# A change to a kernel

A Trainium2 kernel in raw Bass. Each change is traced through the code before it is run; then its result is given, and at the end why.

## The inputs

From the reference program:

~~~python
D_MODEL = 1024
BATCH = 1
SEQ = 512
DEPTH = 2
GRID_W = 64
CTX_LEN = 256
N_MIXERS = 2
N_GLA_LAYERS = (DEPTH + 1) // 2
N_MLA_LAYERS = DEPTH // 2
EPS = 1e-6
GLA_HEADS = 4
GLA_DK = D_MODEL // 2 // GLA_HEADS
GLA_DV = D_MODEL // GLA_HEADS
GLA_GATE_RANK = 16
GLA_GATE_NORMALIZER = 16.0
GLA_CHUNK = 64
GLA_IN = 2 * GLA_HEADS * GLA_DK + 2 * GLA_HEADS * GLA_DV
MLA_HEADS = 8
MLA_NOPE = 128
MLA_ROPE = 64
MLA_QK = MLA_NOPE + MLA_ROPE
MLA_V = 128
MLA_Q_RANK = 384
MLA_KV_RANK = 256
MLA_DOWN = MLA_Q_RANK + MLA_KV_RANK + MLA_ROPE
ROPE_THETA = 10000.0
ROPE_FREQS = MLA_ROPE // 4
Q_BLOCK = 128
D_FF = 2816
CONV_W = 3
HEAD_DIM = 64
SWA_Q_HEADS = 8
SWA_KV_HEADS = 2
WINDOW = 128
BLOCK = 128
DIFF_HEADS = 4
DIFF_QK_DIM = 64
DIFF_V_DIM = 2 * DIFF_QK_DIM
D_FF_2 = ((8 * D_MODEL // 3 + 127) // 128) * 128
CONV_WIDTH = 3
NEG = -1e30
SWA_Q = SWA_Q_HEADS * HEAD_DIM
SWA_KV = SWA_KV_HEADS * HEAD_DIM
DIFF_Q = DIFF_HEADS * 2 * DIFF_QK_DIM
DIFF_V = DIFF_HEADS * DIFF_V_DIM
def setup_inputs(seed=0):
    out = dict(first_inputs(seed))
    for name, value in second_inputs(seed + 1).items():
        if name != "x":
            out[name + "_2"] = value
    return out
def setup_inputs(seed=0):
    import zlib
    import numpy as np
    out = dict(_drawn_inputs(seed))
    spreads = {}
    factors = {'gla_gate_b': 4.126,
     'gla_out_norm': 4.358,
     'mla_q_lora_norm': 8.0,
     'mla_kv_lora_norm': 3.168,
     'mla_q_norm': 8.0,
     'mla_k_norm': 8.0,
     'ffn_conv_b': 3.029,
     'qn_a_2': 8.0,
     'kn_a_2': 8.0,
     'sink_2': 8.0,
     'qn_b_2': 5.516,
     'kn_b_2': 5.922,
     'lk2_2': 4.175,
     'subln_2': 3.916,
     'g_ffn_2': 3.25,
     'conv_b_2': 4.673}
    for name, (base, spread) in spreads.items():
        noise = np.random.default_rng([zlib.crc32(name.encode()), seed]).standard_normal(out[name].shape)
        drawn = base * np.exp(spread * noise) if base else spread * noise
        out[name] = __import__('jax').numpy.asarray(drawn.astype(out[name].dtype))
    for name, factor in factors.items():
        out[name] = (out[name] * factor).astype(out[name].dtype)
    return out
~~~

## The kernel

This version passes the check below. Parts that the changes do not touch are left out, as marked.

~~~python
from contextlib import ExitStack
import numpy as np
import concourse.bass as bass
from concourse import mybir
F32 = mybir.dt.float32
F32R = mybir.dt.float32r
I32 = mybir.dt.int32
ALU = mybir.AluOpType
ACT = mybir.ActivationFunctionType
AX = mybir.AxisListType
P = 128
D = 1024
DT = D // P
NX, NC_ = 512, 256
NT = NX + NC_
SEG_X, SEG_C = (0, NX), (NX, NT)
ALL, ONLY_X = (SEG_X, SEG_C), (SEG_X,)
# ... lines 18 to 28 left out
LIFT = 20
SLOT = FH * P
ARENA = 32768
RING = 3 * SLOT
# ... lines 33 to 40 stand in the diff
C_ID, C_ONE, C_BLK, C_LAM, C_SEL, C_FIX = 0, 128, 256, 384, 390, 392
PC_COS, PC_SIN, PC_MASK = 128, 640, 1152
PC_SCAN, PC_FWD, PC_BWD = 0, 768, 896
PC = 1536
def constants():
    fix = np.zeros((P, C_FIX), np.float32)
    fix[:, C_ID:C_ID + P] = np.eye(P)
# ... lines 48 to 56 left out
    i = np.arange(P)
    gla = np.zeros((P, PC), np.float32)
    gla[:, PC_SCAN:PC_SCAN + NT] = (np.arange(NT) % CHUNK != 0)
    gla[:, PC_FWD:PC_FWD + P] = i[:, None] <= i[None, :]
    gla[:, PC_BWD:PC_BWD + P] = i[:, None] >= i[None, :]
    def rotary(angle):
        t = np.zeros((P, PC), np.float32)
        two = np.concatenate([angle, angle]).astype(np.float64)
        sign = np.where(i % 2 == 0, -1.0, 1.0)[:, None]
        t[:, PC_COS:PC_COS + NX] = np.cos(two)
        t[:, PC_SIN:PC_SIN + NX] = sign * np.sin(two)
        return t
    tok = np.arange(NX)
    f = np.arange(64)
    inv = (np.float32(10000.0) ** (-np.arange(16, dtype=np.float32) / np.float32(16))).astype(np.float32)
# ... lines 72 to 77 left out
    return np.concatenate([fix, gla, axial, plain], axis=1).astype(np.float32)
# ... lines 79 to 81 left out
class Counts:
    def __init__(self, sems):
        self.sems, self.n, self.passed = sems, {k: 0 for k in sems}, []
    def at(self, name, lag=0, on=None):
        v = self.n[name] - lag
        return (self.sems[on or name], v) if v > 0 else None
    def next(self, name, by=1):
        self.n[name] += by
        return self.at(name)
    def out(self, name, by=1):
        self.n[name] += by
        self.passed = [*self.passed[-1:], self.at(name)]
        return self.sems[name], by
    def before_last(self):
        return self.passed[0] if len(self.passed) == 2 else None
def columns(w, c, n=P):
    return w[:, c:c + n]
def two(w, c0, c1):
    return np.concatenate([w[:, c0:c0 + 64], w[:, c1:c1 + 64]], axis=1)
# ... lines 101 to 103 left out
def second_columns(w, m):
    return columns(w, m * P) if m == 5 or m > 13 else paired(columns(w, m * P), 32)
def apart(a, b):
    out = np.zeros((a.shape[0], P), np.float32)
    out[:, 0:16], out[:, 64:80] = a, b
    return out
def ffn_tiles(up, down):
    out = []
    for half in range(2):
        for i in range(FH):
            out += [(8, P, lambda g, c=part * FF + (half * FH + i) * P: columns(up(g), c)) for part in range(2)]
        out += [(FH, P, lambda g, r=half * FH * P, c=m * P: columns(down(g)[r:r + FH * P], c)) for m in range(8)]
    return out
def weight_tiles():
    t = [(8, P, lambda g: apart(g["gla_gate_w1"][0, 0], g["gla_gate_w1"][0, 1]))]
    t += [(8, P, lambda g, c=m * P: columns(g["gla_w_in"][0], c)) for m in range(24)]
    t += [(8, P, lambda g, c=m * P: columns(g["gla_w_out"][0], c)) for m in range(8)]
    t += ffn_tiles(lambda g: g["ffn_w_up"][0], lambda g: g["ffn_w_down"][0])
    t += [(8, P, lambda g, c=m * P: columns(g["mla_w_down"][0], c)) for m in range(5)]
# ... lines 123 to 129 stand in the diff
        t += [(8, P, lambda g, l=l, c=j * 64: paired(two(g["w_in_2"][l], c, c + 256), 32)) for j in range(4)]
        t += [(8, P, lambda g, l=l, m=m: second_columns(g["w_in_2"][l], m)) for m in range(4, 18)]
        for part in range(2):
# ... lines 133 to 138 stand in the diff
        return ADA_FIRST + b
    return 48 + n // 3 if n % 3 == 0 else 64 + n - n // 3 - 1
def paired_rows(w):
    return np.concatenate([w[a + 64 * j:a + 64 * j + 64] for j in range(4) for a in (0, 256)] + [w[512:]], axis=0)
# ... lines 143 to 145 left out
VECTORS = (
# ... lines 147 to 151 left out
    ("gate_one", 1, lambda g: np.isin(np.arange(P), (16, 80)).astype(np.float32)[None]),
    ("lift", 1, lambda g: np.full((1, P), LIFT * np.log(2.0), np.float32)),
# ... lines 154 to 171 left out
    ("sinks", 16, lambda g: np.repeat(g["sink_2"].reshape(2, 2, 4).transpose(0, 2, 1).reshape(-1, 1), P, axis=1)),
    ("zero", 1, lambda g: np.zeros((1, P), np.float32)),
)
N_VEC = sum(n for _, n, _ in VECTORS)
def twice(v):
    return np.concatenate([v, v], axis=1)
def both_gates(w, b):
    out = np.zeros((P, w.shape[2]), np.float32)
# ... lines 180 to 182 left out
def padded(v):
    return np.concatenate([v, np.zeros_like(v)], axis=1)
def laid_out(g):
    x = np.concatenate([g["x"][0], g["ctx"][0]], axis=0)
    return {
        "xt": np.ascontiguousarray(x.T.reshape(DT, P, NT).transpose(1, 0, 2).reshape(P, DT * NT)),
        "vectors": np.ascontiguousarray(np.concatenate([f(g) for _, _, f in VECTORS], axis=0).T),
        "ada_first": np.ascontiguousarray(g["w_ada"][0, :, 0:2048].reshape(DT, P, 2, DT, P).transpose(3, 1, 0, 2, 4).reshape(FIRST, P, 2048)),
        "ada": np.ascontiguousarray(g["w_ada"].reshape(2, 1024, 48, P).transpose(0, 2, 3, 1).reshape(ADA_STEPS, P, 1024)[[vector_rows(b) for b in range(ADA_STEPS - ADA_FIRST)]]),
        "c_rows": np.ascontiguousarray(np.broadcast_to(np.concatenate([g["c"].reshape(-1), g["c_ctx"].reshape(-1)]), (P, 2048))),
        "gate_w2": both_gates(g["gla_gate_w2"][0], g["gla_gate_b"][0]),
        "weights": np.concatenate([in_tile_order(f(g)) for _, _, f in weight_tiles()]),
        "const": constants(),
    }
def mla_specs(QN0, QR0, MK0, MV0):
    s = [dict(kind="norm", latent="q", k=3, dmas=2, segs=ONLY_X, half=True, dim=64, gain="qn_rope",
              dst=QR0 + j * NX, rope=QR0 + j * NX) for j in range(4)]
    s += [dict(kind="norm", latent="q", k=3, dmas=1, segs=ONLY_X, half=False, dim=P, gain="qn_nope",
# ... lines 201 to 207 stand in the diff
        return dict(kind="norm", k=8, dmas=dmas, segs=ONLY_X, half=True, dim=64, gain=gain, dst=dst, rope=dst)
    def turned(dst, pitch):
        return dict(kind="turn", k=8, dmas=1, segs=ONLY_X, dst=dst, pitch=pitch)
    s = [normed(QA0 + j * NX, "qn_a", 2) for j in range(4)]
# ... lines 212 to 216 left out
def build(nc, A, out):
    ctx = ExitStack()
    with ctx:
# ... lines 220 to 226 left out
        WL = sb("w_lo", [P, RING], F32R)
        WH = sb("w_hi", [P, RING], F32R)
# ... lines 229 to 255 left out
        for t, k in enumerate(ROWS):
            at = PLACE[-1] + ROWS[t - 1] * P if t else 0
            if not any(a <= t < b for a, b in PACKED):
# ... lines 259 to 264 left out
        PS = ctx.enter_context(nc.psum_tensor("psum", [P, 8, 512], F32))
# ... lines 266 to 273 left out
        def pieces(segs):
# ... lines 275 to 278 left out
            return ((0, HALF), (HALF, HALF)) if segs is ALL else ((0, NX),)
        def width(segs):
            return NT if segs is ALL else NX
        def lin_at(t, segs, slots, upper=0):
            if segs in (SHIFTED, SHIFTED_X) and slots == 4:
                return raw_tile(ALL if segs is SHIFTED else ONLY_X, t - FFN_T[segs is SHIFTED_X])
            if segs is SHIFTED or segs is SHIFTED_X:
                a = t % slots * 1024 + (128 if segs is SHIFTED else 256)
                return PSF[:, a:a + segs[0][1]]
# ... lines 288 to 295 stand in the diff
            return WH[:, PLACE[t]:PLACE[t] + ROWS[t] * P]
        def w_lo(t):
            return WL[:, PLACE[t]:PLACE[t] + ROWS[t] * P]
        def f_(start, size):
            return AF[:, start:start + size]
        def r_(start, size):
            return AR[:, start:start + size]
        def hi_of(nt):
            return lambda k, a=0, n=None: r_(k * nt + a, n or nt)
        def lo_of(nt):
            return lambda k, a=0, n=None: r_(8 * nt + k * nt + a, n or nt)
        ADA0 = 12288
        def ada_weights(k):
            return f_(ADA0 + k * 2048, 2048)
# ... lines 310 to 314 left out
        def ada_block(b):
            if b < MIX_BLOCKS:
                return f_(MIX0 + b % 4 * 1024, 1024)
            return ADA_IN[:, :] if b % 2 else f_(C_ROWS[1] + 2048, 1024)
        V0, W0, QK0, R0, W2_0, Z1_0 = 18432, 0, 12288, 24576, 30720, 31744
        def in_two(at, pitch, first, then):
            return lambda j: at + j * pitch if j < first else then + (j - first) * pitch
# ... lines 322 to 324 left out
        def raw_rows(at, c_at, shift_at, mod, gain):
            return dict(part=lambda k, lo, s: r_(at(k, lo) + (0 if s is SEG_X else c_at), seg_n(s)),
# ... lines 327 to 331 left out
        UP_ROWS = {ALL: raw_rows(lambda k, lo: RAW_WIDE(8 * lo + k), NX, NT, 48, 1),
                   ONLY_X: raw_rows(lambda k, lo: 22528 + (8 * lo + k) * 640, None, NX, 144, 3)}
        def later_rows(gain):
            return dict(part=lambda k, lo, s: r_(RAW0 + 8 * lo * NX + k * NX, NX), shift=None, gain=lambda k, s: gain(k))
        def raw_of(rows, lo):
            return lambda k, a, n: rows["row"](k, lo)(a, n)
        def wide_of(lo):
            return lambda k, a=0, n=NT: r_(NORMAL(8 * lo + k) + a, n)
        def raw_sum(segs):
            return pair(2) if segs is ALL else PS[:, 7, :]
        def raw_tile(segs, j):
            if segs is ALL:
                a = (FFN_T[0] + j + 2) % 4 * 1024 + 128
# ... lines 345 to 350 left out
        def up_at(t, segs):
            return lin_at(t, segs, 4, 4 if segs is ONLY_X and t < FFN_T[1] + 60 else 0)
        CN0, LC0, QN0, QR0, MK0, MV0, KPE0, PT0 = 3072, 18560, 12288, 10240, 16384, 22528, 28672, 29440
# ... lines 354 to 358 left out
        SCALED = [ADA_IN[:, 0:NX], ADA_IN[:, NX:2 * NX]]
        QA0, KA0, VA0, QB0, KB0, VB0, PT2, E2 = 8192, 10240, 10752, 11264, 13312, 15360, 17408, 19456
        names = """setup_dma x_in0 x_in1 x_in2 x_in3 x_in4 x_in5 x_in6 x_in7 pc_dma w_in0 w_in1 w_in2 w_in3 w_in4 w_in5 ada_in0 ada_in1 ada_in2 ada_in3 ada_in4 ada_in5 ada_in6 ada_in7 rows_in rows_silu block_in0 block_in1 block_in2 block_in3 late_in0 late_in1 out_dma w2_dma
            vt_in ready act_own dve_own w_hi w_lo lin_done free_a free_v
# ... lines 363 to 369 stand in the diff
        def conv_col(kind, l, tap, part, half, i):
            if kind == 1:
                return v_("conv_w", l * 132 + tap * 44 + part * FT + half * FH + i)
            return v_("conv_w2", l * 66 + tap * FT + half * FH + i)
# ... lines 374 to 396 left out
        def ffn_sum(t):
            return pair((t + (2 if t == FFN_T[0] else 0)) % 4)
# ... lines 399 to 408 left out
        LATENTS = ((3, NX, LC0, 384, CNQ0), (2, NT, LC0 + 3 * NX, 256, CN0), (1, NT, LC0 + 3 * NX + 2 * NT, 64, None))
        E1 = [T[:, 2 + n, :] for n in range(4)]
        KV_ROOT, KPE_ROOT, KPE_SQ = (f_(a, NT) for a in (6144, 9216, 8448))
        KV_BUFS = [X[:, 3 * t:3 * t + 3, NX:NT] for t in range(2)]
        def thirds(ap):
# ... lines 414 to 425 stand in the diff
        PTB = AF[:, PT2:PT2 + 2048].rearrange("p (t q) -> p t q", q=NX)
        BAND = 9
        def band_step(n):
            return 2 * (n - BAND) if BAND <= n < 18 else None
# ... lines 430 to 435 left out
        def _(sp):
            C = Counts(sems)
            def load(t):
                if FREED[t] > 0:
                    sp.wait_ge(sems["lin_done"], FREED[t])
# ... lines 441 to 460 left out
            sp.dma_start(f_(C_ROWS[0], 2048), A["c_rows"]).then_inc(*C.out("rows_in", 16))
# ... lines 462 to 466 left out
            for t in range(4, N_TILES):
# ... lines 468 to 471 left out
                if t == FFN_T[0] + 3:
                    sp.dma_start(f_(C_ROWS[1], 2048), A["c_rows"]).then_inc(*C.out("rows_in", 16))
# ... lines 474 to 476 left out
                if t == FFN_T[1]:
                    sp.wait_ge(sems["rope_made"], MLA_ROPES)
# ... lines 479 to 485 left out
        def _(pool):
            C = Counts(sems)
            pool.dma_start(CF[:, :], const[:, 0:C_FIX]).then_inc(*C.out("setup_dma", 16))
            def swap_rows(to, dst, landed):
                for row in range(2):
                    pool.dma_start(to[row:P:2, :], AF[1 - row:P:2, dst:dst + NX]).then_inc(*C.out(landed, 16))
            def swap(dst, made, turned):
                pool.wait_ge(sems["tail_made"], made)
                if turned >= 2:
                    pool.wait_ge(sems["rope_made"], turned)
                swap_rows(ROTATED[turned % 2], dst, f"rot_in{turned % 2}")
            pool.wait_ge(sems["lin_done"], FFN_T[0] + 2)
# ... lines 498 to 501 left out
            pool.wait_ge(sems["kpe_made"], 1)
            swap_rows(KPE_TURNED, KPE0, "kpe_in")
            specs = mla_specs(QN0, QR0, MK0, MV0)
            for n in range(4):
                swap(specs[n]["rope"], n + 1, n)
            specs = second_specs(QA0, KA0, VA0, QB0, KB0, VB0)
# ... lines 508 to 514 left out
        def _(pe):
            C = Counts(sems)
            ident, ones, blk = CF[:, C_ID:C_ID + P], CF[:, C_ONE:C_ONE + P], CF[:, C_BLK:C_BLK + P]
            mm = pe.matmul
            def linear(n, segs, hi, lo, free, slots, ready=None, between=None, upper=0, inside=None, freed=None):
                tiles = range(C.n["lin_done"], C.n["lin_done"] + n)
                for t in tiles:
                    if inside is None:
                        pe.wait_ge(sems["w_lo"], t + 1)
                    wait(pe, C.at(free, lag=slots - 1) if freed is None else freed or None)
                    C.n[free] += 1
                n_k = ROWS[tiles[0]]
                for k in range(n_k):
# ... lines 528 to 530 left out
                    for t in tiles:
                        if inside is not None and k == 0:
                            pe.wait_ge(sems["w_lo"], t + 1)
# ... lines 534 to 537 left out
                        if k == n_k - 1:
                            last.then_inc(*C.out("lin_done"))
# ... lines 540 to 547 left out
            def norm_sum(segs, at=None):
                dst = at if at is not None else ffn_sum(C.n["lin_done"]) if segs is ALL else PS[:, 4, :]
# ... lines 550 to 594 left out
            def turn_v(s, behind):
                pe.wait_ge(*C.at("free_a", lag=behind))
# ... lines 597 to 619 left out
            pe.wait_ge(*C.at("free_a"))
# ... lines 621 to 640 left out
                def at(d, t):
                    return PS[:, d, t * P:(t + 1) * P] if t < 4 else PS[:, 2, d * 256 + (t - 4) * P:d * 256 + (t - 3) * P]
# ... lines 643 to 709 left out
            def ffn(segs, raw=False):
# ... lines 711 to 714 left out
                upper = 4 if segs is ONLY_X and not raw else 0
                if raw:
                    linear(1, segs, hi, lo, "free_v", 4, progress("raw_done", 8), between=lambda k: norm_sum(segs) if k == 6 else None)
                else:
                    shifted, rows = SHIFTED if segs is ALL else SHIFTED_X, UP_ROWS[segs]
# ... lines 720 to 723 left out
                    base = C.n["up_taken"]
                    C.n["up_taken"] += FIRST_RAW
                    for n, count in enumerate((0, 1, 2, 3) if segs is ALL else (0, 0, 3, 3)):
                        freed = (sems["up_taken"], base + count) if count else ()
                        linear(1, segs, hi, lo, "free_v", 4, progress("h_done", 8) if n == 0 else None, upper=upper, freed=freed)
                for half in range(2):
                    for m in range((1 if raw else FIRST_RAW + 4) * (half == 0), 2 * FH):
                        linear(1, segs, hi, lo, "free_v", 4, upper=upper)
                    residual(segs, a_hi, a_lo, progress("act_ready", FH))
            ffn(ALL)
            class Tail:
                def __init__(self):
                    self.n = 0
                def stage2(self, spec, behind):
                    par = self.n % 2
                    self.n += 1
                    pe.wait_ge(*C.at("free_a", lag=behind))
                    wait(pe, C.at("tail_sum", lag=1, on="tail_made"))
                    dst = flat(2 + par)
                    if spec["kind"] == "norm":
                        if spec["segs"] is ALL:
                            dst = pair(2 + par)
                        for s, n in pieces(spec["segs"]):
                            last = mm(dst[:, s:s + n], blk if spec["half"] else ones, T[:, par, s:s + n], start=True, stop=True)
                    else:
# ... lines 749 to 759 stand in the diff
            pe.wait_ge(*C.at("free_v", lag=1))
            linear(1, SHIFTED_X, wide_hi, wide_lo, "down_taken", 2, progress("raw_done", 8),
                   between=lambda k: norm_sum(ALL, pair(2)) if k == 6 else None)
            def latent_sum(m):
                if m == 2:
                    pe.wait_ge(*C.next("kpe_squared"))
                    pe.wait_ge(sems["rs_made"], ROOTS_AHEAD + 1)
                else:
                    pe.wait_ge(*C.next("lat_sum"))
                segs = ONLY_X if m == 0 else ALL
                dst = PS[:, 4, :] if m == 0 else pair(2)
                src = KPE_SQ if m == 2 else SQSUM
                for s, n in pieces(segs):
                    last = mm(dst[:, s:s + n], blk if m == 2 else ones, src[:, s:s + n], start=True, stop=True)
                last.then_inc(*C.out("sum_done"))
            for m in range(1, 6):
                linear(1, SHIFTED_X if m < 3 else SHIFTED, wide_hi, wide_lo, "down_taken", 2)
                if m == 3:
                    latent_sum(0)
            C.n["free_a"] += 6
            latent_sum(1)
            specs = mla_specs(QN0, QR0, MK0, MV0)
            def lin(n, s):
                if n == 0:
                    pe.wait_ge(*C.next("cn_done", 3))
                if n == 12:
                    pe.wait_ge(*C.next("cn_done", 2))
                if s["latent"] == "q":
                    h2, l2 = (lambda k, a, m: r_(CNQ0 + k * NX + a, m)), (lambda k, a, m: r_(CNQ0 + 1536 + k * NX + a, m))
                else:
                    h2, l2 = (lambda k, a, m: r_(CN0 + k * NT + a, m)), (lambda k, a, m: r_(CN0 + 1536 + k * NT + a, m))
                linear(1, s["segs"], h2, l2, "free_a", 2)
                if n == 0:
# ... lines 793 to 802 stand in the diff
                return 2 * (n // 8) + n % 2, n // 2 % 4
            def plain(n):
                h, q = block_of(n)
                if n >= 2:
                    pe.wait_ge(sems["e_made"], n - 1)
                for a, m in ((0, NX), (NX, NC_)):
                    mm(flat(2 + n % 2)[:, a:a + m], f_(QN0 + h * NX + q * P, P), f_(MK0 + h * NT + a, m), start=True, stop=False)
            def rotated(p):
                for a, m in ((0, NX), (NX, NC_)):
                    for n in (2 * p, 2 * p + 1):
                        h, q = block_of(n)
                        rows = slice(64 * (n % 2), 64 * (n % 2) + 64)
                        last = mm(flat(2 + n % 2)[:, a:a + m], AF[rows, QR0 + h // 2 * NX + q * P:QR0 + h // 2 * NX + (q + 1) * P],
                                  AF[rows, KPE0 + a:KPE0 + a + m], start=False, stop=True)
                last.then_inc(*C.out("sc_done"))
            def turn(n):
# ... lines 819 to 824 left out
            def values(n):
                h, q = block_of(n)
                pe.wait_ge(sems["pt_made"], n + 1)
                if q == 0 and h >= 2:
                    pe.wait_ge(sems["y_done"], h - 1)
                for t in range(6):
                    last = mm(PS[:, 2 + h % 2, q * P:(q + 1) * P], VM[:, t, h * P:(h + 1) * P], PT1[n % 4][:, t * P:(t + 1) * P],
# ... lines 832 to 842 stand in the diff
                        values(s - 4)
                    if s + 2 < 32:
                        plain(s + 2)
                if p + 1 < 16:
# ... lines 847 to 851 left out
            specs = second_specs(QA0, KA0, VA0, QB0, KB0, VB0)
# ... lines 853 to 855 left out
            for l in range(2):
                def sums():
                    norm_sum(ONLY_X)
                    pe.wait_ge(*C.next("lam_in"))
                    mm(PS[:, 5, 0:2], ones, ST[:, 32:34], start=True, stop=True).then_inc(*C.out("lam_sum"))
                first, t0 = C.n["free_a"], C.n["lin_done"]
                tails, turns, normed = C.n["tail_sum"], MLA_ROPES + ROPES * l, MLA_NORMS + 13 * l
                base, fed = C.n["nm_made"], C.n["y_done"]
                def taken_from(n):
                    if specs[n]["kind"] == "norm":
                        pe.wait_ge(sems["tail_rs"], normed + sum(s["kind"] == "norm" for s in specs[:n + 1]))
                    else:
                        pe.wait_ge(sems["tail_made"], tails + n + 1)
                def tail(n):
                    pe.wait_ge(sems["free_a"], first + n + 1)
# ... lines 871 to 877 left out
                    last.then_inc(*C.out("tail_sum"))
                def scores(n):
# ... lines 880 to 883 left out
                    if n == 0:
                        pe.wait_ge(sems["rope_made"], turns + 5)
                        pe.wait_ge(sems["tail_made"], tails + 6)
# ... lines 887 to 893 left out
                def turn(n):
# ... lines 895 to 921 left out
                def wide_scores(n):
                    j, q = n // 4, n % 4
                    if q == 0:
                        pe.wait_ge(sems["rope_made"], turns + 10 + j)
# ... lines 926 to 938 left out
                    def at(k):
                        if n == 0 and k == 3:
                            sums()
                        if p is not None:
                            if k == 0:
                                scores(p)
                            if k == 2:
                                turn(p - 1)
                            if k == 4:
                                values(p - 2)
                                scores(p + 1)
                        if n == 17 and k == 3:
                            wide_scores(0)
                        if n and k == (3 if p is None else 5):
                            tail(n - 1)
                        if n == 17 and k == 6:
                            wide_scores(1)
                        if p is not None:
                            if k == 6:
                                turn(p)
                            if k == 7:
                                values(p - 1)
# ... lines 961 to 967 left out
                def turn(n):
# ... lines 969 to 988 left out
                def square_sum(j):
                    pe.wait_ge(*C.next("od_made"))
                    C.n["sub_rs"] += 1
                    mm(PS[:, 0 if j == 3 else 2, :], ones, T[:, 1, 0:NX], start=True, stop=True).then_inc(*C.out("sum_done"))
# ... lines 993 to 1023 left out
        def _(act):
            C = Counts(sems)
            eps = CF[:, C_LAM + 5:C_LAM + 6]
            def step(out_, in_, func, signal, after=None, **kw):
                wait(act, after or C.before_last())
                act.activation(out_, in_, func, **kw).then_inc(*C.out(signal))
# ... lines 1030 to 1039 left out
            def ahead():
                t = C.n["lin_done"]
                C.n["lin_done"] += 1
                split_to(t + 2)
                if C.n["w_hi"] == t + 3 and t + 3 < N_TILES and FREED[t + 3] < t:
                    split_to(t + 3)
                return t
# ... lines 1047 to 1111 left out
            def ffn_up(kind, l, half, segs):
                nt = width(segs)
                for i in range(FH):
                    raw = kind == 2
                    for part in range(2):
# ... lines 1117 to 1121 left out
                        if kind == 1 or part == 0:
# ... lines 1123 to 1125 left out
                            elif half == 0 and 2 * i + part < FIRST_RAW:
                                src = raw_taken_to(segs, 2 * i + part)
                                act.wait_ge(*C.next("up_taken"))
                                if i == part == 0:
                                    act.wait_ge(sems["h_done"], (3 if segs is ALL else 4) * DT)
# ... lines 1131 to 1134 left out
                            else:
                                act.wait_ge(*C.at("lin_done"))
# ... lines 1137 to 1195 left out
            for m in range(25):
                t = ahead()
                act.wait_ge(*C.at("lin_done"))
# ... lines 1199 to 1280 left out
            def pipeline(specs, slots, latents):
                for n in range(len(specs) + 1):
                    latents(n)
                    if n < len(specs):
                        par, sp_ = n % 2, specs[n]
                        t = ahead()
                        act.wait_ge(*C.at("lin_done"))
                        wait(act, C.at("tail_sum", on="tail_made"))
                        src, nt = lin_at(t, sp_["segs"], slots), width(sp_["segs"])
                        if sp_["kind"] == "norm":
                            step(T[:, par, 0:nt], src, ACT.Square, "act_own")
                            step(T[:, 2 + par, 0:nt], src, ACT.Copy, "free_a")
                        else:
                            step(T[:, par, 0:nt], src, ACT.Copy, "free_a")
                    if n >= 1:
                        par, sp_ = (n - 1) % 2, specs[n - 1]
                        C.n["tail_sum"] += 1
                        if sp_["kind"] == "norm":
                            act.wait_ge(*C.at("tail_sum"))
                            nt = width(sp_["segs"])
                            src = pair(2 + par) if sp_["segs"] is ALL else PS[:, 4 + 2 * par, :]
                            inverse_root(T[:, 4 + par, 0:nt], src, sp_["dim"], "tail_rs")
            load_set(LN_EXP_SET)
            act.wait_ge(*C.next("sum_done"))
            inverse_root(DOWN_RS, thirds(pair(2)), D, "rs_made")
            def squares(m):
                n_t, nt, base, _, _ = LATENTS[m]
                wait(act, C.at("free_a"))
                for t in range(n_t):
                    step(KPE_SQ if m == 2 else T[:, t, 0:nt], f_(base + t * nt, nt), ACT.Square, "kpe_squared" if m == 2 else "lat_sq")
# ... lines 1311 to 1313 left out
            def latent_high(m):
                n_t, nt, _, _, dst = LATENTS[m]
                for t in range(n_t):
                    act.wait_ge(*C.next("t_made"))
                    if m:
                        step(thirds(r_(dst + t * nt, nt)), KV_BUFS[t], ACT.Copy, "h_hi")
                    else:
                        step(r_(dst + t * nt, nt), T[:, 3 if t % 2 == 0 else 5, 0:nt], ACT.Copy, "h_hi")
            def latents(n):
                if n == 0:
                    latent_root(1)
                if n == 1:
# ... lines 1326 to 1331 stand in the diff
                segs = ONLY_X if m < 3 else ALL
                for s in segs:
                    part = down_latent(m)[:, s[0]:s[1]]
                    step(part, part, ACT.Identity, "free_a" if s is segs[-1] else "act_own",
# ... lines 1336 to 1344 left out
            pipeline(mla_specs(QN0, QR0, MK0, MV0), 2, latents)
            SC = float(192) ** -0.5
            def exps(n):
                b = n % 2
                act.wait_ge(*C.next("nm_made"))
                step(E1[n % 4], flat(2 + b), ACT.Exp, "e_made", scale=SC,
                     bias=ST[:, 16 * b + 1:16 * b + 2], accum_out=ST[:, 16 * b + 2:16 * b + 3])
            def turned(n):
                act.wait_ge(*C.next("tp_done"))
                step(PT1[n % 4], flat(0), ACT.Copy, "pt_made")
# ... lines 1355 to 1363 stand in the diff
                    if p > 4 and p % 4 == 1:
                        outputs(2 * (p // 4 - 1) + s % 2)
            residual(ONLY_X, True, UP_ROWS[ONLY_X])
            ffn(1, 1, ONLY_X, mod_shift(1, 1), gain=later_rows(lambda m: v_("g_attn", m)))
            specs = second_specs(QA0, KA0, VA0, QB0, KB0, VB0)
            SC = 0.125
            for l in range(2):
# ... lines 1371 to 1373 left out
                ahead()
                tails, summed = C.n["tail_made"], C.n["tail_sum"]
                def squared(n):
                    act.wait_ge(*C.next("raw_scaled"))
                    if n >= 2:
                        act.wait_ge(sems["tail_sum"], summed + n - 1)
                    step(T[:, n % 2, 0:NX], T[:, 2 + n % 2, 0:NX], ACT.Square if specs[n]["kind"] == "norm" else ACT.Copy, "free_a")
                def tail_root(n):
                    if specs[n]["kind"] != "norm":
                        return
                    act.wait_ge(sems["tail_sum"], summed + n + 1)
                    if n >= 2:
                        act.wait_ge(sems["tail_made"], tails + n - 1)
                    inverse_root(T[:, 4 + n % 2, 0:NX], PS[:, 0, :], 64, "tail_rs")
                def exps(n):
                    if n >= 16:
                        return
                    q, w = n % 4, window(n % 4)[1] * P
                    act.wait_ge(*C.next("nm_made"))
                    for hf in range(2):
                        e = f_(E2 + q * 1024 + hf * w, w)
                        step(e, e, ACT.Exp, "act_own", scale=SC, bias=ST[:, 16 * q + 4 + hf:16 * q + 5 + hf],
                             accum_out=ST[:, 16 * q + 8 + hf:16 * q + 9 + hf])
                    step(ST[:, 16 * q + 10:16 * q + 12], ST[:, 16 * q + 6:16 * q + 8], ACT.Exp, "e_made")
# ... lines 1398 to 1470 left out
        def _(dve):
            C = Counts(sems)
            def step(op, signal, *args, after=None, **kw):
                wait(dve, after or C.before_last())
                op(*args, **kw).then_inc(*C.out(signal))
            tt, stt, ts, cp = dve.tensor_tensor, dve.scalar_tensor_tensor, dve.tensor_scalar, dve.tensor_copy
            def split_to(last):
                while C.n["w_lo"] <= min(last, N_TILES - 1):
                    t = C.n["w_lo"]
                    dve.wait_ge(sems["w_hi"], t + 1)
                    step(tt, "w_lo", w_lo(t), raw(t), w_hi(t).bitcast(F32), ALU.subtract)
            def ahead():
                t = C.n["lin_done"]
                C.n["lin_done"] += 1
                split_to(t + 2)
                return t
            def up_norm(segs, gain, shift):
# ... lines 1488 to 1495 left out
                def taken(j):
                    src = raw_tile(segs, j)
                    dve.wait_ge(sems["lin_done"], t + j + 1)
# ... lines 1499 to 1529 left out
            def modulation(b):
# ... lines 1531 to 1534 left out
                for s in (1, 0) if rows < 64 else (0,):
                    dst = ada_block(b) if s == 0 else scratch.rearrange("p a n -> p (a n)")[:, 0:1024]
# ... lines 1537 to 1542 left out
            def residual(segs, gate, squares, upper=0, rows=None):
                nt = width(segs)
                for m in range(8):
# ... lines 1546 to 1552 left out
                    dve.wait_ge(*C.at("lin_done"))
# ... lines 1554 to 1580 left out
            def ffn_up(kind, l, half, segs):
                nt = width(segs)
                for i in range(FH):
                    raw = kind == 2
                    for part in range(2):
# ... lines 1586 to 1591 left out
                        if raw and part == 0:
                            dve.wait_ge(*C.at("lin_done"))
# ... lines 1594 to 1598 left out
                        else:
                            dve.wait_ge(*C.at("lin_done"))
# ... lines 1601 to 1790 left out
            dve.wait_ge(sems["lin_done"], 25)
# ... lines 1792 to 1823 left out
            def rotate(dst, key=False):
                r = (C.n["rope_made"] - 1) % 2
                dve.wait_ge(*C.next("kpe_in" if key else f"rot_in{r}", 32))
# ... lines 1827 to 1829 left out
            def pipeline(specs, latents):
                for n in range(len(specs) + 1):
                    latents(n)
                    if n < len(specs):
                        ahead()
                    if 1 <= n <= len(specs):
                        par, s_ = (n - 1) % 2, specs[n - 1]
                        C.n["tail_sum"] += 1
                        nt = width(s_["segs"])
                        if s_["kind"] == "norm":
                            dve.wait_ge(*C.next("tail_rs"))
                            step(stt, "tail_made", f_(s_["dst"], nt), T[:, 2 + par, 0:nt], v_(s_["gain"]), T[:, 4 + par, 0:nt],
                                 ALU.mult, ALU.mult)
                        else:
                            dve.wait_ge(*C.at("tail_sum"))
                            rows = AF[:, s_["dst"]:s_["dst"] + nt // P * s_["pitch"]].rearrange("p (t v) -> p t v", v=s_["pitch"])[:, :, 0:P]
                            step(cp, "tail_made", rows, flat(2 + par)[:, 0:nt].rearrange("p (t v) -> p t v", v=P))
                    if n >= ROPE_LAG and specs[n - ROPE_LAG].get("rope") is not None:
                        rotate(specs[n - ROPE_LAG]["rope"])
            dve.wait_ge(*C.next("rs_made"))
            def taken(m):
                t = C.n["lin_done"] - 1
                src = lin_at(t, SHIFTED_X if m < 3 else SHIFTED, 2)
                dve.wait_ge(*C.at("lin_done"))
# ... lines 1854 to 1856 left out
                if m >= 3:
                    step(tt, "down_taken", to[:, NX:NT], src[:, NX + 2:WIDE], DOWN_RS[:, 2], ALU.mult)
            def latent_sum(m):
                nt, n_t = NX if m == 0 else NT, 3 - m
                dve.wait_ge(*C.next("lat_sq", n_t))
                for t in range(1, n_t):
                    step(tt, "lat_sum" if t == n_t - 1 else "dve_own", SQSUM[:, 0:nt],
                         T[:, 0, 0:nt] if t == 1 else SQSUM[:, 0:nt], T[:, t, 0:nt], ALU.add, after=None if t == 1 else C.at("dve_own"))
            def latent(m):
                n_t, nt, base, _, dst = LATENTS[m]
                dve.wait_ge(*C.next("rs_made"))
                for t in range(n_t):
                    buf = T[:, 3 if t % 2 == 0 else 5, 0:nt]
                    step(stt, "t_made", buf, f_(base + t * nt, nt), v_("q_lora", t), T[:, 4, 0:nt], ALU.mult, ALU.mult)
                    dve.wait_ge(*C.next("h_hi"))
                    a = dst + t * nt
                    step(tt, "cn_done", r_(a + 1536, nt), buf, r_(a, nt).bitcast(F32), ALU.subtract)
            def latents(n):
                _, nt, base, _, dst = LATENTS[1]
                if n == 0:
                    dve.wait_ge(*C.next("rs_made"))
                    for t in range(2):
                        step(stt, "t_made", KV_BUFS[t], thirds(f_(base + t * nt, nt)), v_("kv_lora", t), thirds(KV_ROOT), ALU.mult, ALU.mult)
                if n == 1:
                    dve.wait_ge(*C.next("rs_made"))
                    step(stt, "kpe_made", f_(KPE0, nt), f_(LATENTS[2][2], nt), v_("kn_rope"), KPE_ROOT, ALU.mult, ALU.mult)
                if n == 2:
                    for t in range(2):
                        dve.wait_ge(*C.next("h_hi"))
                        a = dst + t * nt
                        step(tt, "cn_done", thirds(r_(a + 1536, nt)), KV_BUFS[t], thirds(r_(a, nt).bitcast(F32)), ALU.subtract)
# ... lines 1888 to 1893 stand in the diff
                if m == 2:
                    latent_sum(0)
                if m == 3:
                    latent(0)
                if m == 4:
                    latent_sum(1)
            pipeline(mla_specs(QN0, QR0, MK0, MV0), latents)
            SC = float(192) ** -0.5
            def negated_max(n):
                b = n % 2
                if b == 0:
                    dve.wait_ge(*C.next("sc_done"))
                step(dve.reduce_max, "dve_own", ST[:, 16 * b:16 * b + 1], flat(2 + b), AX.X)
                step(ts, "nm_made", ST[:, 16 * b + 1:16 * b + 2], ST[:, 16 * b:16 * b + 1], -SC, None, ALU.mult, after=C.at("dve_own"))
            def probs(n):
                b = n % 2
                dve.wait_ge(*C.next("e_made"))
                step(dve.reciprocal, "dve_own", ST[:, 16 * b + 3:16 * b + 4], ST[:, 16 * b + 2:16 * b + 3])
                step(ts, "p_made", E1[n % 4], E1[n % 4], ST[:, 16 * b + 3:16 * b + 4], None, ALU.mult, after=C.at("dve_own"))
            def low(h):
# ... lines 1914 to 1920 stand in the diff
                    negated_max(2 * p + 1)
                if ended is not None:
                    low(ended)
                if p < 16:
                    probs(2 * p)
                    probs(2 * p + 1)
# ... lines 1927 to 1930 left out
            specs = second_specs(QA0, KA0, VA0, QB0, KB0, VB0)
            one = lambda m, s: G1S[:, 0:1]
            dve.wait_ge(*C.next("pc_dma", 16))
            for l in range(2):
                for c in range(2):
                    step(tt, "lam_in" if c else "dve_own", ST[:, 32 + c:33 + c], v_(f"lq{c + 1}", l), v_(f"lk{c + 1}", l), ALU.mult)
                t0 = ahead()
# ... lines 1938 to 1943 left out
                def stats(n):
# ... lines 1945 to 1947 left out
                    return f_(E2 + q * 1024, 2 * w).rearrange("p (h k) -> p h k", h=2), 16 * q, w, PC_MASK + (lo_k - q + 1) * P
# ... lines 1949 to 1959 left out
                def probs(n):
                    e, s, w, _ = stats(n)
                    dve.wait_ge(*C.next("e_made"))
                    step(tt, "dve_own", ST[:, s + 12:s + 14], ST[:, s + 8:s + 10], ST[:, s + 10:s + 12], ALU.add)
                    step(dve.reciprocal, "dve_own", ST[:, s + 12:s + 14], ST[:, s + 12:s + 14], after=C.at("dve_own"))
                    step(tt, "p_made", e, e, ST[:, s + 12:s + 14].rearrange("p (h o) -> p h o", o=1).broadcast_to([P, 2, w]), ALU.mult,
                         after=C.at("dve_own"))
# ... lines 1967 to 1970 left out
                def scaled(n):
                    dve.wait_ge(sems["lin_done"], t0 + n + 1)
                    step(tt, "raw_scaled", halves(T[:, 2 + n % 2, 0:NX]), halves(lin_at(t0 + n, ONLY_X, 2, t0)), RS, ALU.mult,
                         after=C.at("tail_made") if n >= 2 else None)
                def tail(n):
                    s_ = specs[n]
                    if s_["kind"] == "norm":
                        dve.wait_ge(*C.next("tail_rs"))
                        step(stt, "tail_made", f_(s_["dst"], NX), T[:, 2 + n % 2, 0:NX], v_(s_["gain"], l), T[:, 4 + n % 2, 0:NX],
                             ALU.mult, ALU.mult)
                    else:
                        dve.wait_ge(sems["tail_sum"], tails + n + 1)
# ... lines 1983 to 2035 left out
                for n in range(16):
# ... lines 2037 to 2042 left out
                    else:
                        dve.wait_ge(*C.at("lin_done"))
# ... lines 2045 to 2073 left out
~~~

## The check

Each version is built for the chip and then run in the instruction-level simulator with its race detector on. The run must end, and the outputs must be finite and agree with the reference within bounds. A version can fail by a data race, a semaphore race, a deadlock, NaN or inf, wrong values, a read of memory that it has not written, or a refusal by the build. The simulator fills memory that was never written with NaN and refuses most reads of bytes that still belong to an earlier tile. The race detector takes semaphore waits and drains, with what follows from them, as order. Queue order serves between TensorE's matmuls and transposes, except in the row-tile case below; on another engine it does not order a compute instruction's write after an earlier compute instruction's read, whatever the distance. It also counts as data races, when nothing orders them, two engines on one PSUM bank and 32-partition quadrant, reads included; two matmuls from different row tiles of one tiling mode into one bank and quadrant; and two Pool instructions in which different Q7 cores both read or both write the same 16 partitions, the cores being counted from each operand's start partition. A wait on an engine's compute instruction covers its earlier compute instructions. Most reads of SBUF or PSUM bytes last written under another tensor's name are refused, padding included.

## Change 1, to the kernel above

~~~diff
--- before.py
+++ after.py
@@ -33,8 +33,9 @@
 N_IN = 6
 GLA_OUT = 25
 ADA_FIRST, ADA_STEPS, FIRST = 16, 96, 8
-FFN_T = (33, 135)
-PACKED = ((0, 25), (93, 136), (195, 229), (289, 323))
+FFN_T = (33, 129)
+PACKED = ((0, 25), (93, 130), (189, 223), (283, 317))
+V_T = FFN_T[1] - 10
 LN_EXP_SET = 6
 SILU_SET = 18
 LAMBDA_INIT = [0.8 - 0.6 * float(np.exp(-0.3 * l)) for l in range(2)]
@@ -123,7 +124,8 @@
     t += [(8, P, lambda g: paired(two(g["mla_w_down"][0], 640, 640), 16))]
     t += [(3, P, lambda g, c=j * 384 + 128: paired(two(g["mla_w_uq"][0], c, c + 192), 16)) for j in range(4)]
     t += [(3, P, lambda g, c=h * 192: columns(g["mla_w_uq"][0], c)) for h in range(8)]
-    t += [(2, P, lambda g, c=h * 256 + o: columns(g["mla_w_ukv"][0], c)) for o in (0, 128) for h in range(8)]
+    t += [(2, P, lambda g, c=h * 256: columns(g["mla_w_ukv"][0], c)) for h in range(8)]
+    t += [(8, P, lambda g, u=u: value_columns(g["mla_w_ukv"][0], u)) for u in range(2)]
     t += [(8, P, lambda g, c=m * P: columns(g["mla_w_out"][0], c)) for m in range(8)]
     t += ffn_tiles(lambda g: g["ffn_w_up"][1], lambda g: g["ffn_w_down"][1])
     for l in range(2):
@@ -133,6 +135,8 @@
             t += [(4, P, lambda g, l=l, r=part * 512, c=m * P: columns(paired_rows(g["w_out_2"][l])[r:r + 512], c)) for m in range(8)]
         t += ffn_tiles(lambda g, l=l: g["w_up_2"][l], lambda g, l=l: g["w_down_2"][l])
     return t
+def value_columns(w, u):
+    return np.concatenate([columns(w, h * 256 + 128) for h in range(4 * u, 4 * u + 4)], axis=1)
 def vector_rows(b):
     n = b - 32
     if n < 0:
@@ -201,7 +205,6 @@
                dst=QN0 + h * NX) for h in range(8)]
     s += [dict(kind="norm", latent="kv", k=2, dmas=1, segs=ALL, half=False, dim=P, gain="kn_nope",
                dst=MK0 + h * NT) for h in range(8)]
-    s += [dict(kind="turn", latent="kv", k=2, dmas=1, segs=ALL, dst=MV0 + h * P, pitch=D) for h in range(8)]
     return s
 def second_specs(QA0, KA0, VA0, QB0, KB0, VB0):
     def normed(dst, gain, dmas=1):
@@ -288,8 +291,8 @@
             if segs is ALL:
                 return pair((t + upper + (2 if FFN_T[0] <= t < FFN_T[0] + 60 else 0)) % slots)
             if slots == 4:
-                return PS[:, upper + t % 4, :]
-            return PS[:, (upper + 2 * (t - upper)) % 4, :] if upper else PS[:, 2 * (t % 2), :]
+                return PS[:, upper + (t - FFN_T[1] + 3) % 4, :]
+            return PS[:, (2 * t - upper - FFN_T[1] + 3) % 4, :] if upper else PS[:, 2 * (t % 2), :]
         def raw(t):
             return RAW[:, PLACE[t]:PLACE[t] + ROWS[t] * P]
         def w_hi(t):
@@ -363,7 +366,7 @@
             tr_done cs_made ada_done ada_turned rows_made mod_made res_sq sq_added sum_done rs_made t_made h_hi h_done
             vt_done z_shared z_done z_taken l_made b_made exps_made ends_made ks_made lk_made qk_made q2_made kt_done kt_made sc_done mt_made
             state_done upd o_done o_taken sq_made on_made ot_done ot_taken gated u_made silu_made prod_made act_hi act_ready
-            tail_sum tail_rs tail_made rot_in0 rot_in1 kpe_in rope_made down_taken up_taken lat_sq lat_sum kpe_squared cn_done kpe_made
+            tail_sum tail_rs tail_made rot_in0 rot_in1 kpe_in rope_made down_taken v_done v_even v_odd up_taken lat_sq lat_sum kpe_squared cn_done kpe_made
             nm_made e_made p_made tp_done pt_made pv_done y_hi y_done od_made
             lam_in lam_sum lam_exp sub_rs zero_made raw_hi raw_done raw_scaled dve_gate""".split()
         sems = {n: ctx.enter_context(nc.semaphore(n)) for n in names}
@@ -414,12 +417,18 @@
             return ap.rearrange("p (a b) -> p a b", a=3)
         ROOTS_AHEAD = 4
         DOWN_RS = X[:, 0:3, NX:NT]
+        def value_bank(i):
+            return PS[:, (2, 3, 0, 1)[i % 4], :]
+        def value_ready(i):
+            return (sems["lin_done"], V_T + 1 + i // 6) if i % 6 == 5 else (sems["v_done"], i + int(i < 5))
+        def value_rows(i):
+            return f_(MV0 + i % 6 * D + i // 6 * NX, NX)
         def down_latent(m):
             return f_(LC0 + (m * NX if m < 3 else 3 * NX + (m - 3) * NT), NX if m < 3 else NT)
         def down_shift(m):
             return ST[:, 48 + 2 * m:50 + 2 * m]
         MLA_ROPES, ROPES, ROPE_LAG = 5, 13, 4
-        MLA_TAILS = 28
+        MLA_TAILS = 20
         KPE_TURNED = f_(8448, NX)
         ROTATED = [ADA_IN[:, 0:NX], ADA_IN[:, NX:2 * NX]]
         PT1 = [AF[:, PT0 + i * NT:PT0 + (i + 1) * NT] for i in range(4)]
@@ -749,11 +758,13 @@
                         for t in range(width(spec["segs"]) // P):
                             last = pe.transpose(dst[:, t * P:(t + 1) * P], T[:, par, t * P:(t + 1) * P], ident)
                     last.then_inc(*C.out("tail_sum"))
-            def pipeline(specs, lin):
+            def pipeline(specs, lin, beside):
                 tail = Tail()
                 for n in range(len(specs) + 1):
                     if n < len(specs):
                         lin(n, specs[n])
+                    else:
+                        beside()
                     if n >= 1:
                         tail.stage2(specs[n - 1], int(n < len(specs)))
             wide_hi, wide_lo = raw_of(DOWN_ROWS, 0), raw_of(DOWN_ROWS, 1)
@@ -793,10 +804,26 @@
                     latent_sum(2)
                 if n == 1:
                     pe.wait_ge(sems["rs_made"], ROOTS_AHEAD + 2)
-            pipeline(specs, lin)
-            pe.wait_ge(*C.at("tail_sum", on="tail_made"))
-            pe.wait_ge(sems["rope_made"], MLA_ROPES)
-            pe.wait_ge(*C.at("free_a"))
+            def value_row(i):
+                t = C.n["lin_done"]
+                if i % 6 == 0:
+                    pe.wait_ge(sems["w_lo"], t + 1)
+                if i < 4:
+                    pe.wait_ge(*C.at("free_a", lag=int(i < 2)))
+                else:
+                    pe.wait_ge(sems["v_odd" if i % 2 else "v_even"], i // 2 - 1)
+                a = CN0 + i % 6 * P
+                for k in range(2):
+                    w = slice(k * NX, (k + 1) * NX)
+                    rows_hi, rows_lo = r_(a + k * NT, P), r_(a + 1536 + k * NT, P)
+                    mm(value_bank(i), rows_hi, w_hi(t)[:, w], start=(k == 0), stop=False)
+                    mm(value_bank(i), rows_lo, w_hi(t)[:, w], start=False, stop=False)
+                    last = mm(value_bank(i), rows_hi, w_lo(t)[:, w], start=False, stop=(k == 1))
+                last.then_inc(*C.out("lin_done" if i % 6 == 5 else "v_done"))
+            def first_values():
+                value_row(0)
+                value_row(1)
+            pipeline(specs, lin, first_values)
             VM = AF[:, MV0:MV0 + 6 * D].rearrange("p (t v) -> p t v", v=D)
             first = C.n["nm_made"]
             def block_of(n):
@@ -832,11 +859,20 @@
                               start=(t == 0), stop=(t == 5))
                 if q == 3:
                     last.then_inc(*C.out("pv_done"))
+            for i in range(2, 6):
+                value_row(i)
+            pe.wait_ge(*C.at("tail_sum", on="tail_made"))
+            pe.wait_ge(sems["rope_made"], MLA_ROPES)
             plain(0)
             plain(1)
             rotated(0)
+            for i in range(6, 12):
+                value_row(i)
             for p in range(18):
                 for s in (2 * p, 2 * p + 1):
+                    if s == 2:
+                        pe.wait_ge(*C.next("v_even", 6))
+                        pe.wait_ge(*C.next("v_odd", 6))
                     if 2 <= s < 34:
                         turn(s - 2)
                     if s >= 4:
@@ -1326,6 +1362,12 @@
                     latent_root(2)
                 if n == 2:
                     latent_high(1)
+                if n == 20:
+                    ahead()
+                    value_row(0)
+            def value_row(i):
+                act.wait_ge(*value_ready(i))
+                step(value_rows(i), value_bank(i), ACT.Copy, "v_even")
             for m in range(6):
                 ahead()
                 act.wait_ge(*C.next("down_taken"))
@@ -1355,9 +1397,17 @@
             def outputs(h):
                 act.wait_ge(*C.next("pv_done"))
                 step(r_(h * NX, NX), PS[:, 2 + h % 2, :], ACT.Copy, "y_hi")
+            value_row(2)
+            value_row(4)
+            ahead()
+            exps(0)
+            value_row(6)
+            exps(1)
+            value_row(8)
+            value_row(10)
             for p in range(18):
                 for s in (2 * p, 2 * p + 1):
-                    if s < 32:
+                    if 2 <= s < 32:
                         exps(s)
                     if 2 <= s < 34:
                         turned(s - 2)
@@ -1888,6 +1938,12 @@
                 if n == ROPE_LAG:
                     dve.wait_ge(*C.next("pc_dma", 16))
                     rotate(KPE0, True)
+                if n == 20:
+                    ahead()
+                    value_row(1)
+            def value_row(i):
+                dve.wait_ge(*value_ready(i))
+                step(cp, "v_odd", value_rows(i), value_bank(i))
             for m in range(6):
                 ahead()
                 taken(m)
@@ -1914,7 +1970,17 @@
                 dve.wait_ge(*C.next("y_hi"))
                 step(tt, "y_done", r_(8 * NX + h * NX, NX), PS[:, 2 + h % 2, :], r_(h * NX, NX).bitcast(F32), ALU.subtract)
             C.n["sc_done"] = 3 * GH
-            for p in range(18):
+            value_row(3)
+            value_row(5)
+            ahead()
+            negated_max(0)
+            negated_max(1)
+            value_row(7)
+            probs(0)
+            value_row(9)
+            probs(1)
+            value_row(11)
+            for p in range(1, 18):
                 ended = 2 * (p // 4 - 1) if p > 4 and p % 4 == 1 else None
                 if p < 16:
                     negated_max(2 * p)
~~~

### Trace

1. Hunks in order.
   - FFN_T[1], PACKED and the new V_T renumber the tiles.
   - The eight two-row value tiles become two 8-row tiles of `value_columns` (256x512).
   - The eight "turn" specs go.
   - `lin_at` gets a bank offset.
   - Semaphores v_done, v_even, v_odd are added.
   - `value_bank`, `value_ready`, `value_rows` are added, and MLA_TAILS is 20.
   - PE gets `beside`, rows 0-11 and an s == 2 wait.
   - ACT copies the even rows and DVE the odd ones. Both pull scores 0 and 1 out of the loop.

2. Tile numbers. 33+60 = 93; the down projection takes 6, to 99; q takes 12, to 111; kv nope 8, to 119; values 2, to 121; out 8, to 129. So FFN_T[1] = 129 and V_T = 129-10 = 119. Then 129+60 = 189, +34 = 223, +60 = 283, +34 = 317. All PACKED bounds agree.

3. Does the `lin_at` shift keep the banks? Every later tile moved down by 6. Old `t % 4` with t+6 is (t+2)%4; the new (t-126)%4 is the same. In the other form, old (2(t+6)-(upper+6))%4 is (2t-upper+6)%4, and new (2t-upper-126)%4 equals it, since 132 is a multiple of 4. `2 * (t % 2)` keeps parity under 6. The ALL branch serves tiles that did not move. The ONLY_X half of `raw_tile` is left out; the shift preserves what it was matched to.

4. Layout. `value_row` takes `r_(a + k*NT, P)`, 128 latent channels by 128 tokens, as stationary, and 512 weight columns as moving, so the output is token by value. `value_rows(i)` = MV0 + i%6*1024 + i//6*512 matches VM[:, t, h*P], with group u = i//6 holding heads 4u to 4u+3. The last end is 22528+6144 = 28672 = KPE0. Both operands are F32R, the output is exactly one 512-fp32 bank, and start is on the first of six matmuls. The slices of `w_hi(t)` need k-major order with 512 columns; `in_tile_order` is left out, so whether it carries the width cannot be read.

5. First PSUM trips. kv tile 117 used pair(1), banks 2 and 3; tile 118 used pair(0), banks 0 and 1. Rows 0 and 1 write banks 2 and 3 after `free_a` lag 1, which is tile 117's Copy on ACT, following its Square. Rows 2 and 3 write banks 0 and 1 after lag 0, tile 118. The stage2 sums use pairs 2 and 3, banks 4 to 7. No overlap.

6. Reuse. Row 4 (bank 2) waits v_even >= 1: row 0 copied. Row 5 (bank 3) waits v_odd >= 1: row 1. Row 6 (bank 0) waits v_even >= 2: row 2. Row 9 (bank 3) waits v_odd >= 3: row 5. Row 11 (bank 1) waits v_odd >= 4: row 7. Each count names the previous owner of the bank.

7. Ready counts. v_done reaches 5 after row 4; row 5 increments lin_done to 120; row 6 makes v_done 6, and `i + int(i < 5)` gives 6. Row 10 gives 10. Row 11 is lin_done 121 = V_T+2. Increments sit on the last matmul; the Trainium skill's PSUM page says an increment attached to the producing instruction fires on its completion.

8. Could the weight ring deadlock? At n == 20 ACT calls `ahead()` with t = 119 and splits up to tile 121 before copying row 0. If tile 121 needed tile 119's room, row 4 would wait on v_even for ever. The ring holds 33 rows; tiles 119, 120, 121 take 24, and a wrap wastes at most 7, so 31 fits. Tile 122 may need lin_done 120, and it is asked for only at the second `ahead()`, after ACT's row 4. Row 5 then needs only v_odd >= 1, which DVE supplied inside the pipeline. DVE's second `ahead()` waits for ACT's w_hi of 122, which comes by the same path. Tile 120's w_lo was made at t = 118. `ahead()` counts are 20+1+1 = 22 = 12+8+2.

9. Engine interleave. PE: rows 0, 1, stage2 of spec 19, rows 2-5, tail_made 20, rope_made 5, plain 0 and 1, rotated(0), rows 6-11. ACT: rows 2, 4, ahead, exps(0), row 6, exps(1), rows 8, 10. DVE: rows 3, 5, ahead, maxima 0 and 1, row 7, probs(0), row 9, probs(1), row 11. exps(0) needs maximum 0, which needs sc_done from rotated(0), ahead of row 6 on PE. Row 10 needs ACT's row 6, which needs only exps(0). Row 11 needs DVE's row 7, which comes right after the maxima. No cycle.

10. The removed `free_a` wait before plain(0): row 2 now waits for the same count, earlier on PE. tail_made at 20 still follows ACT's root reads of banks 4 to 7 through tail_rs. exps(0) writes T[:, 2] after nm_made, issued on DVE behind every tail_made step.

11. First transpose. turn(0) writes flat(0), banks 0 and 1, at s == 2, and values write banks 2 and 3 from s == 4. `C.next("v_even", 6)` and the v_odd twin stand in front; they cover every copy out of banks 0 to 3 and all of VM. At s = 0 and 1 only plain(2), plain(3) and rotated(1) run, on banks 4 to 7, the plains behind e_made 1 and 2.

12. Are the kv latents overwritten while rows 6-11 read 3072..6144? `low(0)` writes 4096..4608, but behind y_hi, behind pv_done, which PE raises after values, later than row 11. TensorE matmuls complete in program order according to the Trainium skill's TensorE page, so those reads are done.

13. Loop edges. ACT skips s < 2 for exps and DVE starts at p = 1; scores 0 and 1 were already served, and maximum 2 still follows probs 1, so the ST columns keep their order. `ended` is None at p = 0. For ropes the largest spec index is 3, so `n - ROPE_LAG` over 0..20 reaches all of them. Uses of MLA_TAILS are left out; 12+8 = 20 agrees with the specs.

14. Simultaneous PSUM accesses: ACT row 6 on bank 0, DVE row 7 on bank 1, PE row 8 on bank 2, exps on 4-5 against maximum 1 on 6-7. All separate banks. DVE and ACT copies read PSUM and write fp32 SBUF, which is legal.

15. Weighing. No printed line yields a fault. The riskiest new access is turn(0) into banks 0 and 1 beside the last value copies, closed by the v_even and v_odd waits at s == 2. The remaining doubt is the unseen tile ordering of a 512-wide weight. The forecast is a pass.

Verdict before the run: it passes the check (chance of passing: 80 in 100).

### Result

The version passed the check. It also gave the right result on a Trainium2 chip.

## Why change 1 passed

A near version failed with a data race:

~~~text
PsumBankConflict: PSUM bank conflict (core 0): DVE READ(psum) and the earlier PE WRITE(psum) both use PSUM bank 4, partitions 0-31, and nothing orders them: the earlier instruction is PE instruction #6681 and engine DVE is only synchronized with PE instructions through #6657.
Prior Instruction I-8488 :  PE Matmult out=[dt.float32@psum_set+2048:[[4096, 128], [1, 512]]] in=[dt.float32r@arena_r_set+3584:[[32768, 128], [1, 512]], dt.float32r@w_lo_set+3712:[[4224, 128], [1, 128]]] start_tensor_calc=False stop_tensor_calc=True tile_size=(128, 128) tile_position=(0, 0)  update:S[lin_done]++1
[cut]
~~~

From that version to this one:

~~~diff
--- before.py
+++ after.py
@@ -292,6 +292,6 @@
                 return pair((t + upper + (2 if FFN_T[0] <= t < FFN_T[0] + 60 else 0)) % slots)
             if slots == 4:
-                return PS[:, upper + t % 4, :]
-            return PS[:, (upper + 2 * (t - upper)) % 4, :] if upper else PS[:, 2 * (t % 2), :]
+                return PS[:, upper + (t - FFN_T[1] + 3) % 4, :]
+            return PS[:, (2 * t - upper - FFN_T[1] + 3) % 4, :] if upper else PS[:, 2 * (t % 2), :]
         def raw(t):
             return RAW[:, PLACE[t]:PLACE[t] + ROWS[t] * P]
~~~

The easiest break is the renumbering. Sixteen `mla_w_ukv` tiles, eight of keys and eight of values, became 8 + 2 = 10 after `weight_tiles` changed, so every later tile index falls by 6, and 6 mod 4 is 2. The old `PS[:, upper + t % 4, :]` would move each such tile two banks. The new `PS[:, upper + (t - FFN_T[1] + 3) % 4, :]` measures from `FFN_T[1]`: old (t+6) % 4 and new (t-126) % 4 agree. The two-slot form agrees too, since +6 and -126 differ by 132, a multiple of 4.

Other code names banks outright: `norm_sum` uses `PS[:, 4, :]`, `raw_sum` uses `PS[:, 7, :]`, `tail_root` reads `PS[:, 0, :]`. The near version differs only in these two return lines. Its message has PE #6681 writing bank 4 and raising lin_done, against a DVE read ordered only through #6657, 24 instructions earlier, the length of one 8-row tile at three matmuls per row. A tile on `upper` = 4 in bank 4 has t % 4 = 0; the new line puts it in bank 6. The message does not name the DVE read; likely it reads a bank fixed apart from t. The deciding rule is from the message: nothing orders two engines on one bank and partitions. The Trainium skill's PSUM page makes that overlap a hardware error.

The trace in hindsight. The forecast was right. Step 3 decided it: it recounted both bank formulas under the shift of 6 and found the phase kept, which is exactly what the near version lacked. Step 15 ranked `turn(0)` as the riskiest access instead; that one is closed by the v_even and v_odd waits of 6, six copies on each engine. The ready counts, reuse counts and tile sums recount correctly. Step 3 left the ONLY_X half of `raw_tile` unread, step 4 left `in_tile_order`, step 8 assumed the wrap without the placement code, and step 13 left the uses of MLA_TAILS. The pass shows that the 512-wide weights come out in the order the slices need.

To carry over. When a change adds or removes tiles from a numbered sequence, recompute every bank picked by that number modulo the slot count, and compare its phase with code that names banks outright.
